# A change to a kernel

A Trainium2 kernel in Tile. Each change is traced through the code before it is run; then its result is given, and at the end why.

## The inputs

From the reference program:

~~~python
D_MODEL = 1024
BATCH = 1
SEQ = 1024
DEPTH = 1
DEC_BATCH = 8
DEC_SEQ = 4
PAST_LEN = 4096
PAGE_SIZE = 128
HEAD_DIM = 128
SWA_GROUPS = ((128, 1), (512, 4), (2048, 16))
N_SWA = 3
SWA_HEADS = 4
SWA_BAND = 128
GLA_HEADS = 4
GLA_DK = 64
GLA_DV = 128
GLA_RANK = 16
GLA_TAU = 16.0
GLA_CHUNK = 64
MEM_LEN = 256
MEM_HEADS = 4
BRANCH_W = 512
N_BRANCH = 3
D_FF = 2816
ROPE_THETA = 10000.0
EPS = 1e-6
NEG = -1e30
SPLIT_SIZES = (3 * N_SWA * SWA_HEADS * HEAD_DIM,
               GLA_HEADS * GLA_DK,
               GLA_HEADS * GLA_DK,
               GLA_HEADS * GLA_DV,
               GLA_HEADS * GLA_DV,
               GLA_RANK,
               MEM_HEADS * HEAD_DIM)
SPLIT_POINTS = tuple(sum(SPLIT_SIZES[:i + 1]) for i in range(len(SPLIT_SIZES) - 1))
D_IN = sum(SPLIT_SIZES)
kernel_name = 'hybrid_dilated_gla_memory_decode_step'
~~~

The reference program's inputs, by name, type and shape:

~~~text
x_prompt: float32 [1, 1024, 1024]
x_sample: float32 [8, 4, 1024]
mem_prompt: float32 [1, 256, 1024]
cache_swa0: float32 [1, 8, 128, 2, 4, 128]
cache_swa1: float32 [1, 8, 512, 2, 4, 128]
cache_swa2: float32 [1, 8, 2048, 2, 4, 128]
cache_mem_kv: float32 [1, 8, 256, 2, 4, 128]
state_gla: float32 [1, 8, 4, 64, 128]
g_ffn1: float32 [1, 1024]
w_ffn1_in: float32 [1, 1024, 5632]
w_ffn1_out: float32 [1, 2816, 1024]
g_mix: float32 [1, 1024]
w_in: float32 [1, 1024, 6672]
w_gla_a2: float32 [1, 16, 256]
b_gla_a: float32 [1, 256]
g_gla_out: float32 [1, 128]
w_gate: float32 [1, 1024, 3072]
w_branch: float32 [1, 3, 512, 1024]
w_out: float32 [1, 1024, 1024]
g_mem: float32 [1, 1024]
w_mem_kv: float32 [1, 1024, 1024]
g_ffn2: float32 [1, 1024]
w_ffn2_in: float32 [1, 1024, 5632]
w_ffn2_out: float32 [1, 2816, 1024]
g_final: float32 [1024]
~~~

## The kernel

This version passes the check below. Parts that the changes do not touch are left out, as marked.

~~~python
import math
from collections import deque
from contextlib import ExitStack
import numpy as np
import concourse.bass as bass
import concourse.tile as tile
from concourse import mybir
from concourse.masks import make_identity
F32 = mybir.dt.float32
F32R = mybir.dt.float32r
U8 = mybir.dt.uint8
I32 = mybir.dt.int32
AF = mybir.ActivationFunctionType
ALU = mybir.AluOpType
AX = mybir.AxisListType
PSUM = bass.MemoryType.PSUM
DRAM = bass.MemoryType.DRAM
D = 1024
KD = D // 128
SEQ = 1024
DB, DT = 8, 4
NS = DB * DT
PAST = 4096
T = SEQ + NS
NC = 3
C = T // NC
DFF = 2816
NF = DFF // 128
E = 128
H = 4
G = 3
DK = 64
CH = 64
NB = SEQ // 128
MEM = 256
NEG = -1e30
EPS = 1e-6
SCALE = E ** -0.5
DIL = (1, 4, 16)
RES = (1, 4, 8)
COL_Q, COL_K, COL_V = 0, G * H * E, 2 * G * H * E
COL_GQ = 3 * G * H * E
COL_GK = COL_GQ + H * DK
COL_GV = COL_GK + H * DK
COL_GR = COL_GV + H * E
COL_GA = COL_GR + H * E
COL_MQ = COL_GA + 16
HC = T // 4
KH = KD // 2
HID_BLOCKS = (4, 3, 4, 4, 4, 3)
HID_FIRST = 15
NSLAB = 34
QUOTA = (1, 1, 1, 1, 1)
WBUFS = (2, 2, 2)
def cs(c, nch=NC):
    return slice(c * (T // nch), (c + 1) * (T // nch))
def pieces(n):
    return ((0, 0, 128), (128, 0, 128), (n - 128, 384 - n, 128))
class Core:
    def __init__(self, tc, ctx, A, O):
        self.tc, self.nc, self.A, self.O = tc, tc.nc, A, O
        nc = self.nc
        self.cp = ctx.enter_context(tc.tile_pool(name="consts", bufs=1))
        self.wp = ctx.enter_context(tc.tile_pool(name="weights", bufs=2))
        self.tp = ctx.enter_context(tc.tile_pool(name="temps", bufs=2))
        self.sp = ctx.enter_context(tc.tile_pool(name="slabs", bufs=NSLAB))
        self.pp = ctx.enter_context(tc.tile_pool(name="psum", bufs=4, space=PSUM))
        self.dp = ctx.enter_context(tc.tile_pool(name="scratch", bufs=1, space=DRAM))
        self.ident = self.cp.tile([128, 128], F32, name="ident")
        make_identity(nc, self.ident)
        self.ones = self.cp.tile([128, 1], F32, name="ones")
        nc.gpsimd.memset(self.ones, 1.0)
        mean = self.cp.tile([128, 1], F32R, name="mean_v")
        nc.gpsimd.memset(mean.bitcast(F32), 1.0 / E)
        self.mean_v, self.mean_vr = mean.bitcast(F32).to_broadcast([128, 128]), mean.to_broadcast([128, 128])
        self.eps = self.cp.tile([128, 1], F32, name="eps")
        nc.scalar.activation(self.eps, self.ones, AF.Copy, scale=EPS)
        self.half = self.cp.tile([128, 1], F32, name="half")
# ... lines 79 to 81 left out
    def tick(self):
        for q, s in zip(QUOTA, self.streams):
            for _ in range(q):
                while s:
                    try:
                        next(s[0])
                        break
                    except StopIteration:
                        s.popleft()
    def step(self):
        while self.later:
            try:
                next(self.later[0])
                return
            except StopIteration:
                self.later.popleft()
    def finish(self):
        while self.later:
            self.step()
    def flush(self):
        while any(self.streams):
            self.tick()
    def gains(self, names):
        nc = self.nc
        n = sum(self.A[x].shape[1] // 128 for x in names)
        rows = self.cp.tile([n, 128], F32, name="gain_rows")
        cols = self.cp.tile([128, n], F32, name="gain_cols")
# ... lines 109 to 118 left out
    def const(self, name, shape, dt=F32):
        t = self.cp.tile(list(shape), dt, name=name)
        self.nc.sync.dma_start(t, self.A[name])
        return t
    def slab(self, name, dt=F32):
        return self.sp.tile([128, T], dt, tag="s", bufs=NSLAB, name=name)
    def t352(self, name):
        return self.tp.tile([128, C], F32, tag="t352", bufs=7, name=name)
    def t264(self, name):
        return self.tp.tile([128, HC], F32, tag="t352", bufs=7, name=name)
    def t512(self, name):
        return self.tp.tile([128, 512], F32, tag="t512", bufs=4, name=name)
    def small(self, name, n, p=128, bufs=3):
        return self.tp.tile([p, n], F32, tag=f"sm{n}", bufs=bufs, name=name)
    def acc(self):
        return self.pp.tile([128, 512], F32, tag="acc", bufs=4, name="acc")
    def aux(self):
        return self.pp.tile([128, 512], F32, tag="aux", bufs=4, name="aux")
    def raw_weights(self, src, kt, cols):
        raw = self.wp.tile([128, 1024], F32, tag="raw", bufs=WBUFS[0], name="raw")
        self.nc.sync.dma_start(raw[:, :kt * cols].rearrange("p (k c) -> p k c", k=kt), src)
        return raw
    def weights(self, src, kt, cols, slabs=False, raw=None):
        nc = self.nc
        n = kt * cols
        raw = raw or self.raw_weights(src, kt, cols)
        if slabs:
            hi, lo = self.slab("swh", F32R), self.slab("swl", F32R)
        else:
            hi = self.wp.tile([128, 1024], F32R, tag="whi", bufs=WBUFS[1], name="whi")
            lo = self.wp.tile([128, 1024], F32R, tag="wlo", bufs=WBUFS[2], name="wlo")
# ... lines 150 to 153 left out
        return [hv[:, i] for i in range(kt)], [lv[:, i] for i in range(kt)]
    def product(self, ps, w, x, first=True, last=True, more=False):
        (wh, wl), (xh, xl) = w, x
        n = len(wh)
        mm = self.nc.tensor.matmul
        for k in range(n):
            mm(ps, wh[k], xh[k], start=first and k == 0, stop=False, skip_group_check=more)
            mm(ps, wh[k], xl[k], start=False, stop=False, skip_group_check=more)
            mm(ps, wl[k], xh[k], start=False, stop=last and k == n - 1, skip_group_check=more)
    def split(self, hi, lo, x, lo_eng=None):
        self.nc.scalar.copy(hi, x)
        (lo_eng or self.nc.gpsimd).tensor_sub(lo, x, hi.bitcast(F32))
    def rstd(self, ms, p, n):
        nc = self.nc
        y = self.t512("rs_y")[:p, :n]
        t = self.t512("rs_t")[:p, :n]
        nc.scalar.activation(y, ms, AF.Ln, bias=self.eps[:p])
        nc.scalar.activation(y, y, AF.Exp, scale=-0.5)
        nc.vector.tensor_mul(t, y, y)
        nc.vector.scalar_tensor_tensor(t, ms, EPS, t, op0=ALU.add, op1=ALU.mult)
        nc.vector.tensor_scalar(t, t, -0.5, 1.5, op0=ALU.mult, op1=ALU.add)
        nc.vector.tensor_mul(y, y, t)
        return y
    def squares(self, ssq, hv, first):
        nc = self.nc
        if first:
            nc.scalar.activation(ssq, hv, AF.Square)
        else:
            sq = self.tp.tile([128, C], F32, tag="sq", bufs=2, name="sq")[:, :hv.shape[1]]
            nc.scalar.activation(sq, hv, AF.Square)
            nc.gpsimd.tensor_add(ssq, ssq, sq)
    def new_ssq(self, n=C):
        return self.tp.tile([128, C], F32, tag="ssq", bufs=2, name="ssq")[:, :n]
    def rsqrt(self, ssq):
        nc = self.nc
        n = ssq.shape[1]
        y, t = (self.small(f"rq{i}", n) for i in "yt")
        nc.vector.tensor_scalar(t, ssq, 1.0 / D, EPS, op0=ALU.mult, op1=ALU.add)
        nc.gpsimd.tensor_tensor(y, t, self.half.to_broadcast([128, n]), op=ALU.pow)
        return y
    def token_ssq(self, ssq):
        ps = self.aux()[:, :3]
        for i, (t, _, _) in enumerate(pieces(ssq.shape[1])):
            self.nc.tensor.matmul(ps[:, i:i + 1], ssq[:, t:t + 128], self.ones, start=True, stop=True)
        return ps
    def spread(self, parts):
        ps = self.aux()
        at = 0
        for r, a, b in parts:
            n = r.shape[0]
            self.nc.tensor.matmul(ps[:, at:at + b - a], r.to_broadcast([n, 128]), self.ident[:n, a:b],
                                  start=True, stop=True)
            at += b - a
        return ps[:, :at]
    def normed(self, h, c, r, g, x):
        nc = self.nc
        for k in range(KD):
            xn = self.t512("xn")[:, :C]
            nc.vector.scalar_tensor_tensor(xn, h[k][:, cs(c)], g[:, k:k + 1], r, op0=ALU.mult, op1=ALU.mult)
            self.split(x[0][k][:, cs(c)], x[1][k][:, cs(c)], xn, nc.vector if k % 2 else nc.gpsimd)
    def norm_steps(self, ssq, then):
        yield
        yield
        yield
        with self.tc.high_priority():
            y = self.rsqrt(self.token_ssq(ssq))
        yield
        yield
        yield
        with self.tc.high_priority():
            r = self.spread([(y[:, i:i + 1], a, b) for i, (_, a, b) in enumerate(pieces(ssq.shape[1]))])
        then(r)
    def pair(self, name, n=KD):
        hi = [self.slab(f"{name}h{i}", F32R) for i in range(n)]
        lo = [self.slab(f"{name}l{i}", F32R) for i in range(n)]
        return hi, lo
def norm_after(k, h, g, x):
    def start(c):
        ssq = k.new_ssq()
        def feature(n):
            k.squares(ssq, h[n][:, cs(c)], n == 0)
            if n == KD - 1:
                if not x:
                    x.append(k.pair("x"))
                k.later.append(k.norm_steps(ssq, lambda r: k.normed(h, c, r, g, x[0])))
        return feature
    return start
def chunk(x, c, nch=NC):
    return [v[:, cs(c, nch)] for v in x[0]], [v[:, cs(c, nch)] for v in x[1]]
class Forms:
    def __init__(self, k):
        self.k = k
        self.three = [[None] * KH, [None] * KH]
        self.last = [[None] * (KH // 2), [None] * (KH // 2)]
        self.normed = [None] * 4
        self.column = {}
    def chunk(self, c, h, r, g, in_place):
# ... lines 251 to 257 left out
        for i in range(KH):
# ... lines 259 to 261 left out
            if second:
                self.three[p][i].append(k.slab("xs2", F32R))
                if i % 2 == 0:
                    self.last[p][i // 2] = k.slab("xs3", F32R)
                js = 5, 6
            else:
# ... lines 268 to 272 left out
    def at(self, p, i, j):
        if j == 6:
            two = self.last[p][i // 2][:, i % 2 * 2 * HC:(i % 2 + 1) * 2 * HC]
            return two[:, :HC], two[:, HC:]
        t = self.three[p][i][{0: 0, 1: 0, 4: 1, 5: 1, 2: 2, 3: 2}[j]]
        n = j % 2 * HC
        return t[:, n:n + HC], t[:, 2 * HC + n:3 * HC + n]
# ... lines 280 to 297 left out
    def plain(self, c):
        p, js = c // 2, (5, 6) if c % 2 else (0, 1)
        return [[self.at(p, i, j)[part] for j in js for i in range(KH)] for part in range(2)]
    def form(self, p, j):
        return [[self.at(p, i, j)[part] for i in range(KH)] for part in range(2)]
def weight_forms(k, a, b):
# ... lines 304 to 312 left out
    for i, x in enumerate((a1, a2, s2, s1, s3, b2, s4)):
        if i in (0, 2):
            t = k.wp.tile([128, 1024], F32R, tag="whi", bufs=WBUFS[1], name="whi")
        elif i in (1, 3):
            t = k.wp.tile([128, 1024], F32R, tag="wlo", bufs=WBUFS[2], name="wlo")
# ... lines 318 to 326 left out
    def copy(p, name):
        t = keep[p][name] = k.t264(name)
        nc.scalar.copy(t, one[p])
# ... lines 330 to 377 left out
def x_rows(k, which):
    nc = k.nc
    out = []
    for i in which:
        n = 128 if i < NB else NS
        xt = k.slab("xt")[:n, :D]
        src = k.A["x_prompt"][0, i * 128:(i + 1) * 128] if i < NB else k.A["x_sample"].rearrange("b t d -> (b t) d")
        nc.sync.dma_start(xt, src)
        out.append(xt)
    return out
def x_features(k, rows, h, g, x, p, hd):
    nc = k.nc
    at = range(0, 5) if p == 0 else range(5, NB + 1)
# ... lines 391 to 438 left out
def mem_rows(k):
    xt = [k.slab("mem")[:, :D] for i in range(2)]
    for i in range(2):
        k.nc.sync.dma_start(xt[i], k.A["mem_prompt"][0, i * 128:(i + 1) * 128])
    return xt
def mem_kv(k, xt, g, ktd, vd):
# ... lines 445 to 495 left out
    for f in range(0, KD, 2):
# ... lines 497 to 499 left out
        for i in range(2):
            t = slice(i * 128, (i + 1) * 128)
            k.product(pv[i], ([x[:, t] for x in xh[f:f + 2]], [x[:, t] for x in xl[f:f + 2]]), (wh, wl),
                      first=f == 0, last=f == KD - 2)
    for i in range(2):
        v = k.t512("mv")
# ... lines 506 to 508 left out
def norm_forms_after(k, h, g, x, hd):
    def start(c):
        ssq = k.new_ssq(HC)
        def feature(n):
            hv = h[n][:, cs(c, 4)]
            with k.tc.high_priority():
                k.nc.sync.dma_start(hd[n * 128:(n + 1) * 128, cs(c, 4)], hv)
            k.squares(ssq, hv, n == 0)
            if n == KD - 1:
                k.later.append(k.norm_steps(ssq, lambda r: x.chunk(c, [v[:, cs(c, 4)] for v in h], r, g, True)))
        return feature
    return start
# ... lines 521 to 524 left out
    def evac(ps, n, c):
        hv = h[n][:, cs(c, nch)]
        nc.vector.scalar_tensor_tensor(hv, ps, scale, hv, op0=ALU.mult, op1=ALU.add)
# ... lines 528 to 539 left out
        after = after_chunk(c)
# ... lines 541 to 552 left out
def ffn_view(w_in, j):
    wi = w_in.rearrange("(k p) f -> p k f", p=128)
    return [wi[:, :, o + j * 128:o + (j + 1) * 128] for o in (0, DFF)]
def ffn(k, x, w_in, w_out, hd, h, after_chunk, first=None, filler=None, lag=0):
    nc = k.nc
    wo = w_out.rearrange("(k p) f -> p k f", p=128)
    hidd = k.dp.tile([DFF, T], F32, tag="hidd", bufs=2, name="hidd")
    def plain_weights(u, i):
        return k.weights(ffn_view(w_in, u)[i], KD, 128, slabs=u == (1 if first else 0),
                         raw=first[u][i] if first else None)
# ... lines 563 to 573 left out
            def store(t, c):
                nc.sync.dma_start(hidd[j * 128:(j + 1) * 128, cs(2 * p + c, 4)], t)
# ... lines 576 to 591 left out
    tiles = list(range(HID_FIRST, NF)) + list(range(HID_FIRST))
# ... lines 593 to 614 left out
class Mix:
    def __init__(self, k, u, od, ktd, vd, g_gla):
        self.gv = g_gla
        self.k, self.nc, self.u, self.od, self.ktd, self.vd = k, k.nc, u, od, ktd, vd
        self.wi = k.A["w_in"][0].rearrange("(k p) f -> p k f", p=128)
    def proj(self, *parts):
        k = self.k
        ws = [k.weights(self.wi[:, :, col:col + n], KD, n, slabs=i > 0) for i, (col, n, _) in enumerate(parts)]
        for c in range(NC):
            for w, (col, n, evac) in zip(ws, parts):
                k.tick()
                ps = k.acc()[:n, :C]
                k.product(ps, w, chunk(self.u, c))
                evac(ps, c)
    def copy_to(self, s):
        return lambda ps, c: self.nc.scalar.copy(s[:, cs(c)], ps)
    def proj_copy(self, col, n, name):
        s = self.k.slab(name)
        self.proj((col, n, self.copy_to(s[:n])))
        return s
    def gla_begin(self):
# ... lines 636 to 638 left out
        self.caus = k.cp.tile([128, 128], U8, name="caus")
        self.caus_s = k.cp.tile([NS, NS], U8, name="caus_s")
# ... lines 641 to 643 left out
        self.a2 = k.cp.tile([65, H * DK], F32, name="a2")
# ... lines 645 to 650 left out
        raw = k.raw_weights(self.wi[:, :, COL_GA:COL_GA + 16], KD, 16)
        rv = raw[:, :KD * 16].rearrange("p (k c) -> p k c", k=KD)
        ghl = k.wp.tile([128, 1024], F32R, tag="whi", bufs=WBUFS[1], name="whi")
# ... lines 654 to 675 left out
    def log_alpha(self, dst, ps):
        nc = self.nc
        p, n = dst.shape
        t = self.k.t512("la_t")[:p, :n]
        nc.scalar.activation(t, ps, AF.Abs)
        nc.scalar.activation(t, t, AF.Exp, scale=-1.0)
        nc.scalar.activation(t, t, AF.Ln, bias=1.0)
        nc.vector.scalar_tensor_tensor(dst, ps, 0.0, t, op0=ALU.min, op1=ALU.subtract)
    def gla_proj(self, hp, qk=None):
        q, kk, *v = qk or [self.proj_copy(col + hp * 128, 128, "gqk") for col in (COL_GQ, COL_GK)]
        v += [self.proj_copy(COL_GV + (2 * hp + i) * E, E, "gvt") for i in range(len(v), 2)]
        return q, kk, v
    def gla(self, hp, q, kk, v, on):
# ... lines 689 to 694 left out
        def gate_logits(quad):
            ps = k.aux()
            for j in range(4):
                i = quad * 4 + j
                nc.tensor.matmul(ps[:, j * 128:(j + 1) * 128], self.ga[0:65, i * 128:(i + 1) * 128], a2,
                                 start=True, stop=True)
            self.log_alpha(la[:, quads[quad]], ps)
# ... lines 702 to 736 left out
        ends = self.k.tp.tile([128, 24], F32, tag="ends", bufs=2, name="ends")
# ... lines 738 to 741 left out
        def to_tokens(dst, src, quad):
            ps = k.aux()
            for j in range(4):
                i = quad * 4 + j
                nc.tensor.transpose(ps[:, j * 128:(j + 1) * 128], src[:, i * 128:(i + 1) * 128], k.ident)
            nc.scalar.copy(dst[:, quads[quad]], ps)
# ... lines 748 to 755 left out
        def state(c):
            return st[(c - 1) // 8][:, ((c - 1) % 8) * 128:((c - 1) % 8 + 1) * 128]
# ... lines 758 to 779 left out
        def square(o):
            n = o.shape[1]
            sq = k.t512("osq")[:, :n]
            nc.scalar.activation(sq, o, AF.Square)
            if n < 256:
                return [sq]
            two = k.slab("osqs", F32R)
            hi, lo = two[:, :n], two[:, 512:512 + n]
            k.split(hi, lo, sq)
            return [hi, lo]
        def finish(i, o, sq, cols):
            n = o.shape[1]
            ms = k.aux()[:, :n]
            for j, x in enumerate(sq):
                nc.tensor.matmul(ms, k.mean_vr if len(sq) == 2 else k.mean_v, x, start=j == 0, stop=j == len(sq) - 1)
            r = k.rstd(ms, 128, n)
            nc.vector.scalar_tensor_tensor(out[i][:, cols], o, self.gv, r, op0=ALU.mult, op1=ALU.mult)
        def scores(i, quad):
            f = slice(i * 64, (i + 1) * 64)
            att = k.t512("att")
            nc.gpsimd.memset(att, 0.0)
            ps = k.aux()
            for j in range(4):
                tt = slice((quad * 4 + j) * 128, (quad * 4 + j + 1) * 128)
                nc.tensor.matmul(ps[:, j * 128:(j + 1) * 128], ke[f, tt], qe[f, tt], start=True, stop=True)
            nc.vector.copy_predicated(att.rearrange("p (j t) -> p j t", j=4),
                                      self.caus[:, None, :].to_broadcast([128, 4, 128]),
                                      ps.rearrange("p (j t) -> p j t", j=4))
            return att
        def values(i, quad, att):
            f = slice(i * 64, (i + 1) * 64)
            o = k.aux()
            for j in range(4):
                t = quad * 4 + j
                nc.tensor.matmul(o[:, j * 128:(j + 1) * 128], vt[i][:, t * 128:(t + 1) * 128],
                                 att[:, j * 128:(j + 1) * 128], start=True, stop=False, skip_group_check=True)
                for half in range(2):
                    c = 2 * t + half
                    if c:
                        nc.tensor.matmul(o[:, j * 128 + half * 64:j * 128 + half * 64 + 64], state(c)[f],
                                         qe[f, c * 64:(c + 1) * 64], start=False, stop=half == 1,
                                         skip_group_check=True)
            return o
        units = [(i, quad) for i in range(2) for quad in range(2)]
        att, fin = scores(*units[0]), None
        yield
        for n, (i, quad) in enumerate(units):
            o = values(i, quad, att)
            sq = square(o)
            if n + 1 < len(units):
                att = scores(*units[n + 1])
            yield
            finish(i, o, sq, quads[quad])
        ps = k.aux()[:NS, :384]
        nc.tensor.transpose(ps[:, 0:128], v[0][:, ss], k.ident)
        nc.tensor.transpose(ps[:, 128:256], v[1][:, ss], k.ident)
        nc.tensor.transpose(ps[:, 256:384], kd[:, ss], k.ident)
        tok = self.k.tp.tile([NS, 384], F32, tag="tok", bufs=2, name="gtok")
        nc.scalar.copy(tok, ps)
        kdm = k.slab("kdm")[:NS, :DB * 128].rearrange("p (b f) -> p b f", b=DB)
        nc.vector.tensor_mul(kdm, tok[:, None, 256:384].to_broadcast([NS, DB, 128]),
                             self.blk_s[:, :, None].to_broadcast([NS, DB, 128]))
        atts = []
        for i in range(2):
            f = slice(i * 64, (i + 1) * 64)
            ps = k.aux()[:NS, :NS]
            nc.tensor.matmul(ps, ke[f, ss], qe[f, ss], start=True, stop=True)
            att = k.small("att_s", NS, NS, 2)
            nc.gpsimd.memset(att, 0.0)
            nc.vector.copy_predicated(att, self.caus_s, ps)
            atts.append(att)
        yield
        s1 = k.slab("s1")[:, :DB * E].rearrange("p (b v) -> p b v", b=DB)
        for b4 in range(2):
            ps = k.aux().rearrange("p (b v) -> p b v", b=4)
            for j in range(4):
                for i in range(2):
                    nc.tensor.matmul(ps[i * 64:(i + 1) * 64, j], kdm[:, b4 * 4 + j, i * 64:(i + 1) * 64],
                                     tok[:, i * 128:(i + 1) * 128], start=True, stop=True)
            for j in range(4):
                b = b4 * 4 + j
                nc.vector.scalar_tensor_tensor(s1[:, b], s0[:, b], ends[:, 16 + b:17 + b], ps[:, j],
                                               op0=ALU.mult, op1=ALU.add)
        nc.sync.dma_start(k.O["gla_sample"][0, :, 2 * hp:2 * hp + 2].rearrange("b h k v -> (h k) b v"), s1)
        os = []
        for i in range(2):
            f = slice(i * 64, (i + 1) * 64)
            o = k.aux()[:, :NS]
            nc.tensor.matmul(o, tok[:, i * 128:(i + 1) * 128], atts[i], start=True, stop=False, skip_group_check=True)
            for b in range(DB):
                nc.tensor.matmul(o[:, b * DT:(b + 1) * DT], s0[f, b], qe[f, SEQ + b * DT:SEQ + (b + 1) * DT],
                                 start=False, stop=b == DB - 1, skip_group_check=True)
            os.append((o, square(o)))
        yield
        for i in range(2):
            finish(i, *os[i], ss)
    def gla_gate(self, h, on):
        k, nc = self.k, self.nc
        def evac(ps, c):
            s = k.t352("sr")
            nc.scalar.activation(s, ps, AF.Silu)
            nc.vector.tensor_mul(on[:, cs(c)], on[:, cs(c)], s)
        self.proj((COL_GR + h * E, E, evac))
        nc.sync.dma_start(self.od[1][h * E:(h + 1) * E], on)
    def transposed(self, parts, eng):
        k, nc = self.k, self.nc
        ps = k.aux()
        for j, p in enumerate(parts):
            nc.tensor.transpose(ps[:, j * 128:(j + 1) * 128], p, k.ident)
        pt = k.t512("pt")
        n = len(parts) * 128
        if eng is nc.scalar:
            nc.scalar.copy(pt[:, :n], ps[:, :n])
        else:
            eng.tensor_copy(pt[:, :n], ps[:, :n])
        return [pt[:, j * 128:(j + 1) * 128] for j in range(len(parts))]
    def mem_proj(self, h, mqd):
        nc, k = self.nc, self.k
        s = self.proj_copy(COL_MQ + h * E, E, "mq")
        nc.sync.dma_start(mqd[h * E:(h + 1) * E], s)
        def sample_queries():
            yield
            ps = k.aux()[:NS, :E]
            nc.tensor.transpose(ps, s[:, SEQ:T], k.ident)
            t = k.small("mqs", E, NS, 2)
            nc.scalar.copy(t, ps)
            nc.sync.dma_start(self.mqt[h], t)
        k.streams[3].append(sample_queries())
    def mem_head(self, h, mqd):
        k, nc = self.k, self.nc
        kv = k.t512("mkv")
        nc.sync.dma_start(kv[:, :MEM], self.ktd[h * E:(h + 1) * E])
        nc.sync.dma_start(kv[:, MEM:].rearrange("p (j e) -> p j e", j=2), self.vd.rearrange("(j p) (h e) -> p h j e", p=128, h=H)[:, h])
        qo = k.slab("mqo")[:, :SEQ]
        nc.sync.dma_start(qo, mqd[h * E:(h + 1) * E, :SEQ])
        yield
        kvs = k.slab("mkvs", F32R)
        kvh, kvl = kvs[:, :512], kvs[:, 512:1024]
        k.split(kvh, kvl, kv, nc.vector)
        qs = k.slab("mqs", F32R)
        def queries(t):
            q = qs[:, t % 512 * 2:t % 512 * 2 + 512]
            k.split(q[:, :256], q[:, 256:], qo[:, t:t + 256], nc.vector)
        queries(0)
        yield
        def scores(t):
            q = qs[:, t % 512 * 2:t % 512 * 2 + 512]
            qh, ql = q[:, :256], q[:, 256:]
            s = k.aux().rearrange("p (j m) -> p j m", j=2)
            for j in range(2):
                for i, (x, y) in enumerate(((qh, kvh), (qh, kvl), (ql, kvh))):
                    nc.tensor.matmul(s[:, j], x[:, j * 128:(j + 1) * 128], y[:, :MEM], start=i == 0, stop=i == 2)
            mx = k.small("mmx", 2)
            nc.vector.reduce_max(mx, s, axis=AX.X)
            nc.vector.tensor_scalar(mx, mx, -SCALE, None, op0=ALU.mult)
            p = k.t512("mp").rearrange("p (j m) -> p j m", j=2)
            l = k.small("mml", 2)
            for j in range(2):
                nc.scalar.activation(p[:, j], s[:, j], AF.Exp, bias=mx[:, j:j + 1], scale=SCALE,
                                     accum_out=l[:, j:j + 1])
            nc.vector.reciprocal(l, l)
            for j in range(2):
                nc.vector.tensor_scalar(p[:, j], p[:, j], l[:, j:j + 1], None, op0=ALU.mult)
            return p
        def values(po, col, pt):
            ph, pl = pt
            n = 0
            for m in range(2):
                v = slice(MEM + m * E, MEM + (m + 1) * E)
                for x, y in ((kvh, ph), (kvh, pl), (kvl, ph)):
                    nc.tensor.matmul(po[:, col * 128:(col + 2) * 128], x[:, v], y[:, m * 256:(m + 1) * 256],
                                     start=n == 0, stop=n == 5)
                    n += 1
        po, pt = None, None
        for i in range(5):
            if i < 4:
                p = scores(i * 256)
                if i < 3:
                    queries(i * 256 + 256)
                yield
                if i == 0:
                    yield
            if pt is not None:
                if i % 2:
                    po = k.aux()
                values(po, 0 if i % 2 else 2, pt)
                if i % 2 == 0:
                    half = slice((i // 2 - 1) * 512, (i // 2) * 512)
                    nc.scalar.copy(qo[:, half], po)
                    nc.scalar.dma_start(self.od[2][h * E:(h + 1) * E, half], qo[:, half])
                yield
            if i < 4:
                ps = k.aux()
                for j in range(4):
                    nc.tensor.transpose(ps[:, j * 128:(j + 1) * 128], p[:, j % 2, j // 2 * 128:(j // 2 + 1) * 128], k.ident)
                two = k.slab("mpt", F32R)
                pt = two[:, :512], two[:, 512:1024]
                k.split(*pt, ps, nc.vector)
                yield
    def mem_sample(self, h):
        k, nc = self.k, self.nc
        cache = k.A["cache_mem_kv"][0]
        sc = k.small("msc", 2 * NS, 128, 2).rearrange("p (m r) -> p m r", m=2)
        def load(b):
            s = k.slab("mqb")[:, :2 * DT * E].rearrange("p (m t e) -> p m t e", m=2, t=DT)
            kc = k.t352("mkc")[:, :2 * E].rearrange("p (m e) -> p m e", m=2)
            nc.sync.dma_start(s[:, 0], self.mqt[h][b * DT:(b + 1) * DT].partition_broadcast(128))
            nc.sync.dma_start(kc, cache[b, :, 0, h].rearrange("(m p) e -> p m e", p=128))
            return s, kc
        nxt = load(0)
        yield
        for b in range(DB):
            s, kc = nxt
            if b + 1 < DB:
                nxt = load(b + 1)
            for m in (1, 0):
                nc.gpsimd.tensor_mul(s[:, m], s[:, 0], kc[:, m, None, :].to_broadcast([128, DT, E]))
            nc.vector.reduce_sum(sc[:, :, b * DT:(b + 1) * DT], s, axis=AX.X)
            yield
        yield
        yield
        ps = k.aux()[:NS, :MEM]
        for m in range(2):
            nc.tensor.transpose(ps[:, m * 128:(m + 1) * 128], sc[:, m], k.ident)
        p = k.t352("msp")[:NS, :MEM]
        mx, l = k.small("mx", 1), k.small("ml", 1)
        nc.vector.reduce_max(mx[:NS], ps, axis=AX.X)
        nc.vector.tensor_scalar(mx[:NS], mx[:NS], -SCALE, None, op0=ALU.mult)
        nc.scalar.activation(p, ps, AF.Exp, bias=mx[:NS], scale=SCALE, accum_out=l[:NS])
        nc.vector.reciprocal(l[:NS], l[:NS])
        nc.vector.tensor_scalar(p, p, l[:NS], None, op0=ALU.mult)
        def load_v(b):
            vc = k.slab("mvc")[:, :4 * 2 * E].rearrange("p (b m e) -> p b m e", b=4, m=2)
            for j in range(4):
                nc.sync.dma_start(vc[:, j], cache[b + j, :, 1, h].rearrange("(m p) e -> p m e", p=128))
            return vc
        nxt = load_v(0)
        yield
        yield
        ps = k.aux()[:, :2 * NS].rearrange("p (m r) -> p m r", m=2)
        for m in range(2):
            nc.tensor.transpose(ps[:, m], p[:, m * 128:(m + 1) * 128], k.ident[:NS, :NS])
        pt = k.small("mspt", 2 * NS, 128, 2).rearrange("p (m r) -> p m r", m=2)
        nc.vector.tensor_copy(pt, ps)
        yield
        row = k.t352("mrow")[:, :2 * E]
        po = k.aux()[:, :2 * E]
        for b in range(0, DB, 4):
            vc = nxt
            if b + 4 < DB:
                nxt = load_v(b + 4)
            cols = slice(b // 4 * E, (b // 4 + 1) * E)
            for m in range(2):
                for j in range(4):
                    nc.tensor.matmul(po[j * NS:(j + 1) * NS, cols], pt[:, m], vc[:, j, m], start=m == 0, stop=m == 1,
                                     skip_group_check=True)
            yield
        nc.scalar.copy(row, po)
        yield
        o = k.small("mso", NS, 128, 2)
        ps = k.aux()[:, :2 * 128]
        for i in range(2):
            nc.tensor.transpose(ps[:, i * 128:(i + 1) * 128], row[:, i * E:(i + 1) * E], k.ident)
        for i in range(2):
            for j in range(4):
                b = 4 * i + j
                c0 = i * 128 + j * NS + b * DT
                nc.vector.tensor_copy(o[:, b * DT:(b + 1) * DT], ps[:, c0:c0 + DT])
        nc.sync.dma_start(self.od[2][h * E:(h + 1) * E, SEQ:T], o)
    def swa_begin(self):
        k, nc = self.k, self.nc
        self.cos, self.sin = k.slab("cos"), k.slab("sin")
        nc.sync.dma_start(self.cos, k.A["rope_cos"])
        nc.sync.dma_start(self.sin, k.A["rope_sin"])
        self.band = k.const("band", [128, 256])
        self.band2 = k.const("band2", [128, 128])
        self.smask = k.const("smask", [NS, 480])
        self.eye8 = k.const("eye8", [128, DB * DB]).rearrange("p (b c) -> p b c", b=DB)
    @staticmethod
    def permuted(s, g):
        r = RES[g]
        return s[:, :SEQ].rearrange("p (r m) -> p r m", r=r)
    def rope(self, g, dst, smp):
        k, nc = self.k, self.nc
        r = RES[g]
        pv = self.permuted(dst, g)
        def evac(ps, c):
            t1, t2 = k.t352("rp1"), k.t352("rp2")
            cos, sin = self.cos[:, cs(c)], self.sin[:, cs(c)]
            nc.vector.tensor_mul(t1, ps, cos)
            nc.vector.tensor_mul(t2[0:64], ps[64:128], sin[64:128])
            nc.vector.tensor_mul(t2[64:128], ps[0:64], sin[0:64])
            n = min(C, SEQ - c * C)
            m0 = c * C // r
            view = lambda t: t[:, :n].rearrange("p (m r) -> p r m", r=r)
            nc.gpsimd.tensor_add(pv[:, :, m0:m0 + n // r], view(t1), view(t2))
            if n < C:
                nc.gpsimd.tensor_add(smp, t1[:, n:C], t2[:, n:C])
        return evac
    def swa_unit(self, h, g):
        k, nc = self.k, self.nc
        u = (g * H + h) * E
        q, kk, v = k.slab("q"), k.slab("k"), k.slab("v")
        smp = k.tp.tile([128, 2 * NS], F32, tag="smp", bufs=8, name="smp")
        self.proj((COL_Q + u, E, self.rope(g, q, smp[:, 0:NS])))
        self.proj((COL_K + u, E, self.rope(g, kk, smp[:, NS:2 * NS])))
        self.proj((COL_V + u, E, self.copy_to(v)))
        return q, kk, v, smp
    def blocks(self, g):
        if g == 0:
            return [(i, 0, i, i > 0) for i in range(NB)]
        if g == 1:
            return [(m * 4 + r, r, m, m > 0) for m in range(2) for r in range(4)]
        return [(i, i, 0, False) for i in range(NB)]
    def swa_unit_attention(self, h, g, head, q, kk, v, smp):
        k, nc = self.k, self.nc
        qp, kp = self.permuted(q, g), self.permuted(kk, g)
        st = k.tp.tile([128, 2, NB], F32, tag="stat", bufs=4, name="stat")
        og = k.slab("og")[:, :SEQ]
        vt = k.slab("vt")[:, :SEQ]
        vt3 = vt.rearrange("p (i e) -> p i e", e=E)
        vp = v[:, :SEQ]
        blk = self.blocks(g)
        own = self.band[:, 128:] if g < 2 else self.band2
        before = {0: 1, 1: 4, 2: 0}[g]
        P = {}
        def scores(quad):
            pq = k.slab("pq")
            for pr in range(2):
                ps = k.aux()
                two = []
                for j, (col, rr, m, prev) in enumerate(blk[quad * 4 + pr * 2:quad * 4 + pr * 2 + 2]):
                    n = 256 if prev else 128
                    s = ps[:, j * 256:j * 256 + n]
                    nc.tensor.matmul(s, qp[:, rr, m * 128:(m + 1) * 128], kp[:, rr, (m + 1) * 128 - n:(m + 1) * 128],
                                     start=True, stop=True)
                    P[col] = pq[:, (col % 4) * 256:(col % 4) * 256 + n]
                    two.append((s, col, prev))
                for s, col, prev in two:
                    nc.vector.tensor_tensor_reduce(P[col], s, self.band if prev else own, 1.0, 2 * NEG, ALU.add, ALU.max,
                                                   st[:, 0, col:col + 1])
        def softmax(quad):
            nm = k.small("nm", 4)
            nc.vector.tensor_scalar(nm, st[:, 0, quad * 4:quad * 4 + 4], -SCALE, None, op0=ALU.mult)
            for j in range(4):
                col = quad * 4 + j
                nc.scalar.activation(P[col], P[col], AF.Exp, bias=nm[:, j:j + 1], scale=SCALE,
                                     accum_out=st[:, 1, col:col + 1])
        def values_to_tokens(quad):
            ps = k.aux()
            for j in range(4):
                i = quad * 4 + j
                sel = (slice(i * 128, (i + 1) * 128), slice((i // 4) * 512 + i % 4, (i // 4) * 512 + 512, 4),
                       slice(i, SEQ, 8))[g]
                nc.tensor.transpose(ps[:, j * 128:(j + 1) * 128], vp[:, sel], k.ident)
            nc.scalar.copy(vt[:, quad * 512:quad * 512 + 512], ps)
        def transposes(quad):
            ent = []
            for col, rr, m, prev in blk[quad * 4:quad * 4 + 4]:
                if prev:
                    ent.append((col, P[col][:, :128], col - before))
                ent.append((col, P[col][:, -128:] if prev else P[col], col))
            out = []
            for e0 in range(0, len(ent), 4):
                part = ent[e0:e0 + 4]
                pt = self.transposed([p for _, p, _ in part], nc.vector if e0 else nc.scalar)
                out += [(c, pt[i], vb) for i, (c, _, vb) in enumerate(part)]
            return out
        def values(quad, ent):
            po = k.aux()
            for i, (col, pt, vb) in enumerate(ent):
                nc.tensor.matmul(po[:, (col % 4) * 128:(col % 4 + 1) * 128], vt3[:, vb], pt,
                                 start=i == 0 or ent[i - 1][0] != col, stop=i == len(ent) - 1 or ent[i + 1][0] != col)
            if g == 0:
                ov, pv = og[:, quad * 512:quad * 512 + 512], po
            elif g == 1:
                ov = og[:, quad * 512:quad * 512 + 512].rearrange("p (m r) -> p r m", r=4)
                pv = po.rearrange("p (r m) -> p r m", r=4)
            else:
                ov = og.rearrange("p (m r) -> p r m", r=8)[:, quad * 4:quad * 4 + 4]
                pv = po.rearrange("p (r m) -> p r m", r=4)
            nc.scalar.copy(ov, pv)
        out = k.O[f"swa{g}_prompt"][0, 0]
        if g == 0:
            rows = lambda kv, i0, n: out[:, kv, h].unsqueeze(1)
            runs = [(7, 1)]
        elif g == 1:
            rows = lambda kv, i0, n: out[:, kv, h].rearrange("(m r) e -> m r e", r=4)
            runs = [(4, 4)]
        else:
            rows = lambda kv, i0, n: out[:, kv, h].rearrange("(m r) e -> m r e", r=8)[:, i0:i0 + n]
            runs = [(0, 4), (4, 4)]
        ksel = {0: lambda i: kp[:, 0, i * 128:(i + 1) * 128],
                1: lambda i: kp[:, i % 4, (i // 4) * 128:(i // 4 + 1) * 128],
                2: lambda i: kp[:, i]}[g]
        def keys_out(i0, n):
            ps = k.aux()
            for j in range(n):
                nc.tensor.transpose(ps[:, j * 128:(j + 1) * 128], ksel(i0 + j), k.ident)
            kt = k.t512("kt")[:, :n * 128]
            nc.scalar.copy(kt, ps[:, :n * 128])
            nc.scalar.dma_start(rows(0, i0, n), kt.rearrange("p (i e) -> p i e", e=E))
        scores(0)
        yield
        values_to_tokens(0)
        scores(1)
        softmax(0)
        yield
        e0 = transposes(0)
        values_to_tokens(1)
        softmax(1)
        yield
        for run in runs:
            keys_out(*run)
        values(0, e0)
        yield
        for i0, n in runs:
            nc.sync.dma_start(rows(1, i0, n), vt3[:, i0:i0 + n])
        e1 = transposes(1)
        yield
        values(1, e1)
        ps = k.aux()[:NS, :384]
        for j, x in enumerate((smp[:, 0:NS], smp[:, NS:2 * NS], v[:, SEQ:T])):
            nc.tensor.transpose(ps[:, j * 128:(j + 1) * 128], x, k.ident)
        tok = k.tp.tile([NS, 384], F32, tag="tok", bufs=2, name="stok")
        nc.scalar.copy(tok, ps)
        vtok = k.tp.tile([NS, E], F32, tag="vtok", bufs=6, name="vtok")
        nc.vector.tensor_copy(vtok, ps[:, 256:384])
        so = k.O[f"swa{g}_sample"][0].rearrange("b t k h e -> (b t) k h e")
        nc.scalar.dma_start(self.sqt[h * G + g], tok[:, 0:128])
        nc.scalar.dma_start(so[:, :, h], tok[:, 128:384].rearrange("p (k e) -> p k e", k=2))
        yield
        head[g] = dict(st=st, og=og, smp=smp, vtok=vtok)
        k.streams[1].append(self.swa_sample_scores(h, g, head))
        if g == G - 1:
            k.streams[4].append(self.swa_combine(h, head))
    def cache_rows(self, g, kv, h, b):
        c = self.k.A[f"cache_swa{g}"][0, b, :, kv, h]
        return c.rearrange("(m r) e -> m r e", r=DIL[g])[:, :DT]
    def swa_sample_scores(self, h, g, head):
        k, nc = self.k, self.nc
        src = self.sqt[h * G + g]
        def load(b):
            s = k.slab("kq")[:, :2 * DT * E].rearrange("p (x t e) -> p x t e", x=2, t=DT)
            nc.sync.dma_start(s[:, 0], src[b * DT:(b + 1) * DT].partition_broadcast(128))
            if g:
                nc.sync.dma_start(s[:, 1], self.cache_rows(g, 0, h, b))
                kv = s[:, 1]
            else:
                nc.sync.dma_start(s[:, 1, 0], k.A["cache_swa0"][0, b, :, 0, h])
                kv = s[:, 1, 0:1].to_broadcast([128, DT, E])
            return s[:, 0], kv
        yield
        nxt = load(0)
        yield
        for b in range(DB):
            q, kv = nxt
            if b + 1 < DB:
                nxt = load(b + 1)
            nc.gpsimd.tensor_mul(q, q, kv)
            nc.vector.reduce_sum(head["sc"][:, g, b * DT:(b + 1) * DT], q, axis=AX.X)
            if b < DB - 1:
                yield
        if g == G - 1:
            k.streams[3].append(self.swa_sample(h, head))
    def swa_sample(self, h, head):
        k, nc = self.k, self.nc
        sc = head["sc"]
        s = k.aux()[:NS, :480]
        for g in range(G):
            smp = head[g]["smp"]
            nc.tensor.transpose(s[:, g * 128:(g + 1) * 128], sc[:, g], k.ident)
            nc.tensor.matmul(s[:, 384 + g * NS:384 + (g + 1) * NS], smp[:, 0:NS], smp[:, NS:2 * NS], start=True, stop=True)
        p = k.t512("sp")[:NS, :480]
        mx, l = k.small("mx", 1), k.small("ml", 1)
        nc.vector.tensor_tensor_reduce(p, s, self.smask, 1.0, 2 * NEG, ALU.add, ALU.max, mx[:NS])
        nc.vector.tensor_scalar(mx[:NS], mx[:NS], -SCALE, None, op0=ALU.mult)
        nc.scalar.activation(p, p, AF.Exp, bias=mx[:NS], scale=SCALE, accum_out=l[:NS])
        nc.vector.reciprocal(l[:NS], l[:NS])
        nc.vector.tensor_scalar(p, p, l[:NS], None, op0=ALU.mult)
        v0 = k.slab("vc0")[:, :DB * E].rearrange("p (b e) -> p b e", b=DB)
        nc.sync.dma_start(v0, k.A["cache_swa0"][0, :, :, 1, h].rearrange("b m e -> m b e"))
        yield
        ps = k.aux()[:, :6 * NS]
        idn = k.ident[:NS, :NS]
        for g in range(G):
            nc.tensor.transpose(ps[:, g * NS:(g + 1) * NS], p[:, g * 128:(g + 1) * 128], idn)
            nc.tensor.transpose(ps[:NS, (3 + g) * NS:(4 + g) * NS], p[:, 384 + g * NS:384 + (g + 1) * NS], idn)
        pm = k.slab("spm")[:, :G * 256].rearrange("p (g t b c) -> p g t b c", g=G, t=DT, b=DB)
        pn = k.t512("spn")[:NS, :G * 128].rearrange("p (g t b) -> p g t b", g=G, t=DT)
        nc.gpsimd.memset(pn, 0.0)
        for g in range(G):
            pv = ps[:, g * NS:(g + 1) * NS].rearrange("p (b t) -> p t b", t=DT)
            nc.vector.tensor_mul(pm[:, g], pv[:, :, :, None].to_broadcast([128, DT, DB, DB]),
                                 self.eye8[:, None].to_broadcast([128, DT, DB, DB]))
            nc.vector.tensor_copy(pn[:, g, :, :DB], ps[:NS, (3 + g) * NS:(4 + g) * NS].rearrange("p (b t) -> p t b", t=DT))
        def load(g, b):
            vc = k.slab("vc")[:, :2 * DT * E].rearrange("p (b t e) -> p b t e", b=2, t=DT)
            for j in range(2):
                nc.sync.dma_start(vc[:, j], self.cache_rows(g, 1, h, b + j))
            return vc
        todo = [(g, b) for g in range(1, G) for b in range(0, DB, 2)]
        nxt = load(*todo[0])
        yield
        po = k.aux()[:, :E]
        for g in range(G):
            nc.tensor.matmul(po, pn[:, g].rearrange("p t b -> p (t b)"), head[g]["vtok"], start=g == 0, stop=False,
                             skip_group_check=True)
        for b in range(DB):
            for t in range(DT):
                nc.tensor.matmul(po[t * 32:t * 32 + DB], pm[:, 0, t, b], v0[:, b], start=False, stop=False,
                                 skip_group_check=True)
        yield
        for i, (g, b) in enumerate(todo):
            vc = nxt
            if i + 1 < len(todo):
                nxt = load(*todo[i + 1])
            for j in range(2):
                for t in range(DT):
                    nc.tensor.matmul(po[t * 32:t * 32 + DB], pm[:, g, t, b + j], vc[:, j, t], start=False,
                                     stop=i == len(todo) - 1 and j == 1, skip_group_check=True)
            yield
        row = k.t352("srow")[:, :E]
        nc.scalar.copy(row, po)
        yield
        yield
        ps = k.aux()[:, :128]
        nc.tensor.transpose(ps, row, k.ident)
        o = k.small("sso", NS, 128, 2)
        nc.vector.tensor_copy(o.rearrange("p (b t) -> p t b", t=DT), ps.rearrange("p (t b) -> p t b", t=DT)[:, :, :DB])
        nc.sync.dma_start(self.od[0][h * E:(h + 1) * E, SEQ:T], o)
    def swa_combine(self, h, head):
        k, nc = self.k, self.nc
        sd = [k.dp.tile([2, SEQ], F32, tag=f"sd{h}{g}", name=f"sd{h}{g}") for g in range(2)]
        al = k.tp.tile([128, G, 2, NB], F32, tag="al", bufs=2, name="al")
        nc.sync.dma_start(sd[0].rearrange("s (i p) -> p s i", p=128), head[0]["st"])
        nc.sync.dma_start(sd[1].rearrange("s (m p r) -> p (s m) r", p=128, r=4),
                          head[1]["st"].rearrange("p s (m r) -> p (s m) r", r=4))
        nc.vector.tensor_copy(al[:, 2], head[2]["st"])
        yield
        yield
        yield
        for g in range(2):
            nc.sync.dma_start(al[:, g], sd[g].rearrange("s (p i) -> p s i", i=NB))
        yield
        yield
        yield
        m, l = al[:, :, 0], al[:, :, 1]
        mx = k.small("cmx", NB)
        e = k.tp.tile([128, G, NB], F32, tag="ce", bufs=2, name="ce")
        w = k.tp.tile([128, G, NB], F32, tag="cw", bufs=2, name="cw")
        nc.vector.tensor_max(mx, m[:, 0], m[:, 1])
        nc.vector.tensor_max(mx, mx, m[:, 2])
        nc.vector.tensor_sub(e, m, mx[:, None, :].to_broadcast([128, G, NB]))
        nc.scalar.activation(e, e, AF.Exp, scale=SCALE)
        nc.vector.tensor_mul(w, e, l)
        nc.vector.tensor_add(mx, w[:, 0], w[:, 1])
        nc.vector.tensor_add(mx, mx, w[:, 2])
        nc.vector.reciprocal(mx, mx)
        nc.vector.tensor_mul(e, e, mx[:, None, :].to_broadcast([128, G, NB]))
        cd = k.dp.tile([G, SEQ], F32, tag=f"cd{h}", name=f"cd{h}")
        nc.sync.dma_start(cd.rearrange("g (p i) -> p g i", i=NB), e)
        yield
        yield
        yield
        part = lambda i: slice(i * C, min((i + 1) * C, SEQ))
        def load(i, g):
            n = part(i).stop - part(i).start
            t = k.tp.tile([128, C], F32, tag=("sq", "ssq")[(i * G + g) % 2], bufs=2, name="cb")[:, :n]
            nc.sync.dma_start(t, cd[g, part(i)].partition_broadcast(128))
            return t
        todo = [(i, g) for i in range(NC) for g in range(G)]
        got = deque(load(*x) for x in todo[:3])
        for n, (i, g) in enumerate(todo):
            if n % 3 == 0:
                yield
                yield
            if n + 3 < len(todo):
                got.append(load(*todo[n + 3]))
            o, w = head[g]["og"][:, part(i)], got.popleft()
            first = head[0]["og"][:, part(i)]
            (nc.gpsimd if g else nc.vector).tensor_mul(o, o, w)
            if g:
                (nc.vector if g == 1 else nc.gpsimd).tensor_add(first, first, o)
        yield
        nc.sync.dma_start(self.od[0][h * E:(h + 1) * E, :SEQ], head[0]["og"])
    def run(self):
        k = self.k
        mqd = k.dp.tile([H * E, T], F32, name="mqd")
        self.mqt = k.dp.tile([H, NS, E], F32, name="mqt")
        self.sqt = k.dp.tile([H * G, NS, E], F32, name="sqt")
        qk = self.gla_begin()
        on = []
        k.streams[0].append(self.gla(0, *self.gla_proj(0, qk), on))
        self.mem_proj(0, mqd)
        z = self.gla_proj(1)
        self.mem_proj(1, mqd)
        k.flush()
        k.streams[0].append(self.gla(1, *z, on))
        self.mem_proj(2, mqd)
        self.mem_proj(3, mqd)
        self.gla_gate(0, on[0])
        self.gla_gate(1, on[1])
        self.swa_begin()
        for h in range(H):
            head = {"sc": k.tp.tile([128, G, NS], F32, tag="ssc", bufs=2, name="ssc")}
            for g in range(G):
                z = self.swa_unit(h, g)
                k.streams[0].append(self.swa_unit_attention(h, g, head, *z))
                if h == 0 and g < 2:
                    self.gla_gate(2 + g, on[2 + g])
                if g == 0:
                    k.streams[2].append(self.mem_head(h, mqd))
                    k.streams[2].append(self.mem_sample(h))
def gated_branches(k, u, od, order):
    nc = k.nc
    wg = k.A["w_gate"][0].rearrange("(k p) f -> p k f", p=128)
    out = [None] * KD
    late = []
    def load(n, some):
        raw = [k.slab("oraw") for _ in some]
        for r, kk in zip(raw, some):
            nc.sync.dma_start(r, od[n][kk * 128:(kk + 1) * 128])
        return raw
    raw = load(order[0], range(2))
    for i, n in enumerate(order):
        oh, ol = k.pair("o", H)
        raw += load(n, range(2, H))
        for kk in range(H):
            k.split(oh[kk], ol[kk], raw[kk], nc.vector if kk % 2 else nc.gpsimd)
        wb = k.A["w_branch"][0, n].rearrange("(k p) f -> p k f", p=128)
        for t in range(KD):
            if i == 0:
                out[t] = k.slab("merged")
            if t == KD - 2 and i + 1 < len(order):
                if i == 0:
                    k.flush()
                raw = load(order[i + 1], range(2))
            w1 = k.weights(wg[:, :, n * D + t * 128:n * D + (t + 1) * 128], KD, 128)
            w2 = k.weights(wb[:, :, t * 128:(t + 1) * 128], H, 128)
            def gate(c, w1=w1):
                k.tick()
                if i == 0:
                    k.tick()
                pg = k.acc()[:, :C]
                k.product(pg, w1, chunk(u, c))
                s = k.t352("gate")
                nc.scalar.activation(s, pg, AF.Sigmoid)
                return s
            def values(c, s, w2=w2, t=t):
                pb = k.acc()[:, :C]
                k.product(pb, w2, chunk((oh, ol), c))
                ov = out[t][:, cs(c)]
                if i == 0:
                    nc.vector.tensor_mul(ov, pb, s)
                else:
                    nc.vector.tensor_mul(s, pb, s)
                    nc.gpsimd.tensor_add(ov, ov, s)
# ... lines 1438 to 1495 left out
def build(ctx, tc, A, O, dbg=None, stop=None):
    k = Core(tc, ctx, A, O)
    nc = k.nc
    ktd = k.dp.tile([H * E, MEM], F32, name="ktd")
    vd = k.dp.tile([MEM, H * E], F32, name="vd")
    od = [k.dp.tile([H * E, T], F32, name=f"od{n}") for n in range(3)]
    hd = [k.dp.tile([D, T], F32, name=f"hd{i}") for i in range(3)]
    def store_h(n, h):
        for i in range(KD):
            nc.sync.dma_start(hd[n][i * 128:(i + 1) * 128], h[i])
# ... lines 1506 to 1519 left out
    def after(c):
        return norm_after(k, h, g_mix, u)(c)
# ... lines 1522 to 1545 left out
        after = [norm(2 * p + c) for c in range(2)]
# ... lines 1547 to 1558 left out
def shape_constants():
    half = E // 2
    inv = (10000.0 ** (-np.arange(half) / half)).astype(np.float32)
    pos = np.concatenate([np.arange(SEQ), np.tile(PAST + np.arange(DT), DB)]).astype(np.float32)
# ... lines 1563 to 1571 left out
    same = b[:, None] == b[None, :]
# ... lines 1573 to 1576 left out
    return {
# ... lines 1578 to 1581 left out
        "eye8": np.tile(np.eye(DB).reshape(1, -1), (128, 1)).astype(f),
# ... lines 1583 to 1587 left out
_INS = ["x_prompt", "x_sample", "mem_prompt", "cache_swa0", "cache_swa1", "cache_swa2", "cache_mem_kv", "state_gla",
        "g_ffn1", "w_ffn1_in", "w_ffn1_out", "g_mix", "w_in", "w_gla_a2", "b_gla_a", "g_gla_out", "w_gate", "w_branch",
        "w_out", "g_mem", "w_mem_kv", "g_ffn2", "w_ffn2_in", "w_ffn2_out", "g_final"]
_OUTS = [("y_prompt", (1, SEQ, D)), ("y_sample", (DB, DT, D)),
# ... lines 1592 to 1596 left out
def host_arrays(inputs):
    arrays = {n: np.ascontiguousarray(inputs[n]) for n in _INS}
    arrays["g_final"] = arrays["g_final"].reshape(1, D)
    arrays.update({n: np.ascontiguousarray(a) for n, a in shape_constants().items()})
    return {f"in_{n}": a for n, a in arrays.items()}
def kernel(**inputs):
# ... lines 1603 to 1606 left out
    A = {n[3:]: nc.dram_tensor(n, a.shape, mybir.dt.from_np(a.dtype), kind="ExternalInput").ap()
         for n, a in arrays.items()}
    O = {n: nc.dram_tensor(f"out_{n}", s, F32, kind="ExternalOutput").ap() for n, s in _OUTS}
# ... lines 1610 to 1616 left out
~~~

## The check

Each version is built for the chip and then run in the instruction-level simulator with its race detector on. The run must end, and the outputs must be finite and agree with the reference within bounds. A version can fail by a data race, a semaphore race, a deadlock, NaN or inf, wrong values, a read of memory that it has not written, or a refusal by the build. The simulator fills memory that was never written with NaN and refuses most reads of bytes that still belong to an earlier tile. Tile gives a tile its slot at its first write; tiles of one tag take their slots in the order in which the code first writes them, while other ready work may be reordered; a deadlock over slots is found when the kernel is built.

## Change 1, to the kernel above

~~~diff
--- before.py
+++ after.py
@@ -994,8 +994,11 @@
                 nxt = load(b + 1)
             for m in (1, 0):
                 nc.gpsimd.tensor_mul(s[:, m], s[:, 0], kc[:, m, None, :].to_broadcast([128, DT, E]))
-            nc.vector.reduce_sum(sc[:, :, b * DT:(b + 1) * DT], s, axis=AX.X)
+            if b:
+                nc.vector.reduce_sum(sc[:, :, (b - 1) * DT:b * DT], last, axis=AX.X)
+            last = s
             yield
+        nc.vector.reduce_sum(sc[:, :, (DB - 1) * DT:], last, axis=AX.X)
         yield
         yield
         ps = k.aux()[:NS, :MEM]
@@ -1237,9 +1240,11 @@
             if b + 1 < DB:
                 nxt = load(b + 1)
             nc.gpsimd.tensor_mul(q, q, kv)
-            nc.vector.reduce_sum(head["sc"][:, g, b * DT:(b + 1) * DT], q, axis=AX.X)
-            if b < DB - 1:
-                yield
+            if b:
+                nc.vector.reduce_sum(head["sc"][:, g, (b - 1) * DT:b * DT], last, axis=AX.X)
+            last = q
+            yield
+        nc.vector.reduce_sum(head["sc"][:, g, (DB - 1) * DT:], last, axis=AX.X)
         if g == G - 1:
             k.streams[3].append(self.swa_sample(h, head))
     def swa_sample(self, h, head):
~~~

### Trace

1. Hunk one, `mem_sample`: the `reduce_sum` into `sc` moves one trip later, reading `last` (the previous trip's `s`, a "mqb" view of a slab, tag "s", 34 slots). A final reduce is added after the loop, before the two bare yields. Hunk two, `swa_sample_scores`: the same shift for `q` (a "kq" slab view, same tag) into `head["sc"]`. The yield becomes unconditional, so the generator gains one resume, and a final reduce precedes `k.streams[3].append(self.swa_sample(h, head))`. No PSUM, DMA or new tile is involved.

2. Hunk one, indices. For b=0, `if b:` is false and `last = s` binds s0. For b=1 the reduce writes `sc[:, :, 0:4]` from s0. For b=4 it writes 12:16 from s3; for b=7 it writes 24:28 from s6. After the loop `(DB - 1) * DT:` is 28:. `sc` is a view of 2*NS=64 columns as (m=2, r=32), so 28: gives 28:32, four columns, from s7. All 32 columns are written before `nc.tensor.transpose(..., sc[:, m], k.ident)`. Shapes: `s` is [128,2,4,128], reduced over X to [128,2,4]; the output is [128,2,4]. They agree.

3. Hunk one, names. `s` is rebound each trip by `s, kc = nxt`, while `last` keeps the earlier object. Is `last` a view that a later multiply overwrites? Each `load(b)` calls `k.slab("mqb")` anew, so s(b+1) is a separate tile. The multiplies on `s[:, m]` touch only the present trip's tile. The order `(1, 0)` makes m=0 overwrite the query last; unchanged. The reduce of s(b-1) follows its two multiplies in program order, and Tile derives the wait from GpSimd to VectorE.

4. Hunk two, indices. For b=0 nothing is reduced; b=1 writes `head["sc"][:, g, 0:4]` from q0; b=7 writes 24:28 from q6; the tail writes 28:32 from q7, `ssc` being [128, G, NS] with NS=32. `q` is `s[:, 0]`, [128,4,128], reduced to [128,4]. For g=0, `kv` is a broadcast read of `s[:, 1, 0:1]`; the product goes to `s[:, 0]` only. Values match the earlier form.

5. Slots: the question is whether longer life of `last` makes a cycle. In the earlier code, trip b first wrote slab b+1 by DMA, then multiplied and reduced slab b. So slabs b and b+1 lived together. In the new code, at trip b, load(b+1) is issued while s(b-1) is not yet reduced in program order: three slabs b-1, b, b+1 live instead of two. Two generators can do so: `mem_sample` on stream 2 and `swa_sample_scores` on stream 1, so up to two more slabs of 34.

6. What makes that a deadlock: tiles of one tag take slots in first-write order, so load(b+1) needs a slot whose former holder's release can come. If all 34 are held by tiles whose last use lies later in program order than this DMA, and that use on some engine depends on it, the build stalls. The live slabs during the attention phase have to be counted.

7. Persistent slabs in `Mix.run` after `swa_begin`: u, a pair of KD=8 each, 16 (`k.pair("x")` or like; its allocation in `build` is partly unseen, but `chunk(self.u, c)` uses 8 hi and 8 lo). `cos`, `sin`: 2. Total 18. The residual h: `store_h` writes `hd[n]` to DRAM, which suggests h is spilled rather than held; that part is left out. Sixteen remain if so.

8. Heads: `og` for g=0,1,2 is kept until `swa_combine`. Unit attention in progress: q, k, v (3), og, vt, pq up to two (scores(1) written before transposes(0)). The next unit's q, k, v are written by `swa_unit` while the earlier attention runs. The attention generator has six yields and ends on its seventh resume; one unit gives 3 projections × 3 chunks = 9 ticks, so it finishes within the next unit's projections. With `proj((COL_Q + u, ...))` and friends using no `slabs` unless i > 0, projections take no weight slabs.

9. Peak at the early part of unit (h+1, g=0): previous unit's q, k, v = 3, og, vt, pq, pq = 4, own q, k, v up to 3, og of g=0 and 1 = 2: 12. After its attention is done, combine holds three og. Stream 2: `mem_head` holds mqo, mkvs, mqs and one mpt = 4, or `mem_sample` 2 then mvc 2. Stream 1: kq 2. Stream 3: vc0, spm, vc 2 = 4.

10. Summing: 18 persistent + 12 + stream 2 (`mem_sample`) 2 + stream 1 2 + stream 3 up to 4 = 38 as a crude maximum, above 34, though the maxima do not coincide. Staggering matters: in unit n's first ticks v is not written (chunk 0 of V comes at tick 7), pq(0) is written at tick 1 and pq(1) at tick 2, og is not written until `values(0)` at tick 4. At tick 2: previous q,k,v 3, pq 2, vt 1, own q 1, held og 2 = 9. At tick 4 (own k being written): 3 + 2 + vt + og + own q,k 2 + held 2 = 11, with pq(0) freed once transposes(0) ran at tick 3, so 10. At tick 7, attention is ending, own v arrives: about 3 + vt + og + 3 + 2 = 10.

11. Correction to step 10's total: with 10, the sum is 18 + 10 + 2 + 2 + 4 = 36 at worst in the old code. The old code builds, so either the order frees slots first or the maxima are apart. Over-demand in written order is not by itself a deadlock: a slab request merely waits for a release whose readers come earlier in program order. A tile counts as blocking only if its last use comes after the request. At tick 4 the previous q is last read by scores(1) at tick 2, so it is released; kk stays for `keys_out`, v for the transpose of `v[:, SEQ:T]`. The truly needed live count is thus about 9, with stream 3 holding spm and two vc = 3 once v0 is consumed: 18+9+2+2+3 = 34 in the old form.

12. Does stream 3 coincide with stream 1? `swa_sample` for head h is queued after g=2 scores end, and runs while scores of head h+1 g=0 may run: it takes about 15 resumes, and scores of g=0 of h+1 start after that unit's attention, that is in the unit (h+1, g=1), 9 or more ticks later. Scores for g=2 of h run in unit (h+1, 0)'s late ticks and last about 10, so `swa_sample` falls in unit (h+1, 1) and (h+1, 2), together with scores(h+1, 0). So spm plus two vc with three kq can meet. `mem_head` of h+1 (about 15 resumes) runs from unit (h+1, 1) on, holding mqo, mkvs, mqs and one mpt. Also previous-head og may still be held by combine (3, stream 4).

13. Tally of that middle point with the new lifetime, unit (h+1, 2) at tick 4: persistent 18; current-head og 1 or 2; unit slabs 6 to 7; kq 3 (was 2); stream 3 3; `mem_head` 4. Without the previous head's og, that is 35 to 37, against 34 to 36 before. The older code sits at the limit with an `NSLAB = 34` chosen by space, so one more live slab is a real threat. In the first head, the extra `gla_gate` projections stretch the ticks and relax this.

14. Could the release still come first? s(b-1)'s reduce is on VectorE, beside the reduces and copies of other streams. The load of b+1 is written before it, so if the tag is full with later-used tiles, load(b+1) waits for a slot; the multiply of trip b does not need it, and the reduce of b-1 does not need it either. A later reduce of s(b-1) can therefore be scheduled ahead of the pending load as other ready work, and frees a slot. This applies to every kq slab: the reduce depends only on its own multiply, whose inputs are loaded. So `last` is not itself a link in a cycle: its release never waits on load(b+1).

15. The same reading covers step 13: a stall needs the blocked request to hold up the releases of the holders. The extra holder is always releasable, since slab b-1 is loaded, multiplied by GpSimd and reduced into `sc`, which has its own small or "ssc" slot. In the old order, slab b was releasable by the same test. The extra slab costs time, not a cycle.

16. The added yield: `swa_sample_scores` now resumes once more, so `swa_sample` is appended one tick later. Does head h+1's "ssc" tile (bufs=2) or the `smp` (8), `vtok` (6) tags suffer? Scores per g were about 9 resumes (yield, yield, seven more, then the end on the tenth) and become 11 with the last reduce. Units give 9 ticks, with stream 1 a queue: three scores per head take 33 resumes against 27 ticks, so lag grows by 3 ticks per head over the old 30. `tick` on StopIteration pops and runs the next generator in the same trip, so a finish shares its resume with the next start: 10 against 9 per scores, 30 against 27 per head.

17. So the old rate was exactly 9 advances per unit of 9 ticks, kept in step; now each unit slips one tick. Over twelve units, less the extra ticks of two `gla_gate` calls (3 each), the lag reaches about 6 to 12 ticks. Tags with few slots: `smp` 8 tiles, one per unit. `smp` of (h,0) is last read in `swa_sample(h)`'s first resume. The writer eight units later is (h+2, 2), written by rope at its Q projection: 72 ticks after (h,0) began. `swa_sample(h)` starts near tick 27 + 9 + 10·1 + lag ≈ 45 to 57 from there: in time. `vtok` 6: (h,0)'s tile is reused at (h+2, 0), written at tick 6 of the following unit, about tick 54+9+6 = 69 from the start; its last read is `swa_sample`'s third resume, at about 50 to 60. Still ahead, with narrowed room. `ssc` 2: head h+2's first write is at b=1 of scores on the same queue, after head h's scores finished; `swa_sample(h)` read it within a tick or two if stream 3 is free. Stream 3 takes about 16 resumes per head against 27 ticks: free.

18. At the end, `k.flush()` in `gated_branches` runs while any stream remains, and order[0] branches tick twice per chunk, so late work is drained before `raw = load(order[i + 1], ...)`. Which branch comes first is left out. `load` of od rows after flush sees all stores. Memory order through `od[0]` is Tile-tracked.

19. Engine legality: VectorE `reduce_sum` SBUF to SBUF, one input; GpSimd unchanged. No accumulation flags are touched, and no read lands on unwritten columns.

20. Weighing: values and shapes close by steps 2 to 4. The riskiest change is the longer slab lifetime with the slipped queue, which could deadlock over tag "s"; steps 14 and 15 show the extra holder's release never depends on the waiting load, though a slip of stream 1 beside other slab users leaves some doubt. The line that closes it is `nc.vector.reduce_sum(head["sc"][:, g, (b - 1) * DT:b * DT], last, axis=AX.X)`, which needs only loaded data. The forecast is a pass, with deadlock at build the main alternative.

Verdict before the run: it passes the check (chance of passing: 71 in 100).

### Result

The version deadlocked.

~~~text
DeadlockException: Deadlock detected!
Tile raw_17985 (needed by I-17986, InstDMACopy from kernel.py::139) is waiting for a slot of tag 'raw' (without tag= or offset=, a tile's tag is its name) of pool 'weights' (bufs=2); all of that tag's slots are held by raw_17766, raw_17772.
Tile whi_17768 (needed by I-17770, InstTensorCopy from kernel.py::150) is waiting for a slot of tag 'whi' (without tag= or offset=, a tile's tag is its name) of pool 'weights' (bufs=2); all of that tag's slots are held by whi_17376, whi_17382.
Tile kq_17400 (needed by I-17401, InstDMACopy from kernel.py::1227) is waiting for a slot of tag 's' of pool 'slabs' (bufs=34); all of that tag's slots are held by k_16717, mkvs_17018, mqo_16964, mqs_17021, og_16214, og_16727, oh0_17353, oh1_17354, oh2_17355, oh3_17356, ol0_17357, ol1_17358, ol2_17359, ol3_17360, pq_17389, q_16716, spm_17122, v_16718, xh0_8200, xh1_8201, xh2_8202, xh3_8203, xh4_8204, xh5_8205, xh6_8206, xh7_8207, xl0_8208, xl1_8209, xl2_8210, xl3_8211, xl4_8212, xl5_8213, xl6_8214, xl7_8215.
Tile aux_17435 (needed by I-17436, InstMatmult from kernel.py::1117) is waiting for a slot of tag 'aux' (without tag= or offset=, a tile's tag is its name) of pool 'psum' (bufs=4); all of that tag's slots are held by aux_17176, aux_17405, aux_17423, aux_17430.
If the tiles on a line above must be live at the same time, raise bufs= for their tag or give some of them another tag.
  line 1615, in kernel: with tile.TileContext(nc, schedule_with_timeline_sim=True) as tc:
~~~

## Trying a fix

All 34 "s" slots are held when `kq_17400` asks: 16 x, 8 oh/ol, q, k, v, pq, two og, mqo, mkvs, mqs and `spm_17122`; no earlier kq, so the longer life of `last` is not the holder. The unconditional `yield` makes each `swa_sample_scores` cost ten ticks net instead of nine, against nine ticks per unit. Counting from head 0's first projection, head 2's `swa_sample` starts at tick 110 instead of 103. At tick 115, the first gated-branch tick, spm still has matmuls to come; formerly its last was at tick 113. The holders' remaining work likely needs slots queued behind kq, so the raw, whi and aux waits follow. The repair here restores the nine-tick rate. The conditional yield does so for every unit; more slots would only hide the slip. `mem_sample` kept its resume count.

~~~diff
--- before.py
+++ after.py
@@ -1244,5 +1244,6 @@
                 nc.vector.reduce_sum(head["sc"][:, g, (b - 1) * DT:b * DT], last, axis=AX.X)
             last = q
-            yield
+            if b < DB - 1:
+                yield
         nc.vector.reduce_sum(head["sc"][:, g, (DB - 1) * DT:], last, axis=AX.X)
         if g == G - 1:
~~~

Every stream gets its former tick positions back, so spm has its last use written before the oh/ol pairs and the last unit's pq, leaving 33 lasting holders where 34 stood. All reduces except the last stay one trip late; the final one follows its multiply directly. The remaining risk is one more kq and mqb slab alive across a yield under 34 slots, but each needs only its own loaded and multiplied data, so it can be released while a request waits. Chance of passing: 90 in 100.

The patched version passed the check.

The run confirms that the old resume count lifts the deadlock; it does not show the tick numbers one by one, and the patched version was not run on a chip. The patch cures the fault for the check. It gives up only the delay of the last reduce in `swa_sample_scores`. The forecast's "the final one follows its multiply directly" is not exact: in `swa_sample_scores` the reduce of the trip before stands between, with no `yield`, and in `mem_sample` a `yield` stands there too. The tick numbers take stream 0 as empty when the first unit's attention is queued, though part of `gla` is left out, and they take `gated_branches` to follow `run` with no tick between, though the lines of `build` that call them are left out. No other printed place needs the repair.

## Why change 1 failed

The settled slot order decides it: tiles of one tag get slots in the order in which the code first writes them, so one waiting slab holds back every later one, and work that needs those cannot free its own. Before the change nothing guarded the limit of 34 but timing: the nine advances of `swa_sample_scores` matched the nine ticks of a unit, so head 2's `swa_sample` had written its last use of `spm` before the next phase took its slabs.

On a chip. The build stops while the instructions are being ordered, so no program exists and nothing reaches a chip.

The trace in hindsight. Step 18 rests on "late work is drained" by `k.flush()`. That call sits at `t == KD - 2` of the first branch, long after `k.pair("o", H)` has named its eight slabs and `k.split` has filled them. Steps 7 to 13 counted only the unit loop, with `cos` and `sin`, which are absent from the final list.

Step 17 found the slip but tested it on `smp`, `vtok` and `ssc`, never on tag `s`. Its "about 6 to 12 ticks" can be sharpened from the printed yields: the slip is 7 ticks when head 2's scores end and 10 when head 3's end. Step 16's "about 9" and "become 11" mix two counts; its own "10 against 9 per scores" is the right pair.

Steps 14 and 15 hold: no `kq` is among the holders, and the delayed reduces stayed in the patched version, which passed. They cleared the longer lifetime, but the verdict took that for the whole slab question. Walking the first `gate` tick stream by stream, with the `o` pair counted, would have shown the danger.

To carry over. When a change adds a yield to a generator that keeps pace with a fixed number of ticks, total the slip over all units and recount the shared slab tag at the next phase's first allocations, before any flush.
